# A change to a kernel

A Trainium2 kernel in raw Bass. Each change is traced through the code before it is run; then its result is given, and at the end why.

## The inputs

From the reference program:

~~~python
D_MODEL = 2048
BATCH = 1
SEQ = 256
DEPTH = 1
GRID_W = 64
CTX_LEN = 256
EPS = 1e-6
RWKV_HEADS = 16
RWKV_HEAD = 64
RWKV_DIM = RWKV_HEADS * RWKV_HEAD
DECAY_LORA = 96
AAA_LORA = 96
GATE_LORA = 256
N_DIR = 2
DECAY_SCALE = math.exp(-0.5)
LNX_EPS = 64e-5
MLA_HEADS = 16
Q_LORA = 512
KV_LORA = 512
QK_NOPE = 128
QK_ROPE = 64
V_HEAD = 128
ROPE_THETA = 10000.0
ATTN_SCALE = (QK_NOPE + QK_ROPE) ** -0.5
Q_BLOCK = 128
D_FF = 5632
CONV_W = 3
N_BRANCH = 2
RWKV_IN = 3 * RWKV_DIM + N_DIR * DECAY_LORA + N_DIR * AAA_LORA + GATE_LORA
MLA_IN = Q_LORA + KV_LORA + QK_ROPE
GATE_IN = N_BRANCH * D_MODEL
D_IN = RWKV_IN + MLA_IN + GATE_IN
RWKV_SPLITS = [RWKV_DIM, 2 * RWKV_DIM, 3 * RWKV_DIM,
               3 * RWKV_DIM + N_DIR * DECAY_LORA,
               3 * RWKV_DIM + N_DIR * (DECAY_LORA + AAA_LORA)]
DEPTH_2 = 2
D_MIX = D_MODEL
SSD_WIDTH = D_MIX // 2
SSD_HEAD_DIM = 64
SSD_HEADS = SSD_WIDTH // SSD_HEAD_DIM
SSD_GROUPS = 2
SSD_STATE = 128
SSD_CONV = 4
def setup_inputs(seed=0):
    out = dict(first_inputs(seed))
    for name, value in second_inputs(seed + 1).items():
        if name != "x":
            out[name + "_2"] = value
    return out
def setup_inputs(seed=0):
    import zlib
    import numpy as np
    out = dict(_drawn_inputs(seed))
    spreads = {}
    factors = {'norm_mix_pre': 4.386,
     'norm_mix_post': 7.419,
     'norm_ffn_pre': 6.316,
     'norm_ffn_post': 8.0,
     'rwkv_k_k': 6.653,
     'rwkv_k_a': 5.606,
     'rwkv_lnx_w': 8.0,
     'rwkv_lnx_b': 7.663,
     'mla_q_norm': 8.0,
     'mla_kv_norm': 8.0,
     'gate_b': 8.0,
     'ffn_conv_b': 8.0,
     'norm_w_2': 3.899,
     'ssd_conv_b_2': 4.838,
     'ssd_norm_w_2': 6.78,
     'cfm_conv_b_2': 8.0,
     'cfm_ln_w_2': 8.0,
     'cfm_ln_b_2': 8.0,
     'att_q_norm_w_2': 8.0,
     'att_k_norm_w_2': 8.0,
     'att_lambda_q1_2': 8.0,
     'att_lambda_k1_2': 8.0,
     'att_lambda_q2_2': 5.026,
     'att_lambda_k2_2': 3.764,
     'att_subln_w_2': 8.0,
     'ssd_d_2': 64.0}
    for name, (base, spread) in spreads.items():
        noise = np.random.default_rng([zlib.crc32(name.encode()), seed]).standard_normal(out[name].shape)
        drawn = base * np.exp(spread * noise) if base else spread * noise
        out[name] = __import__('jax').numpy.asarray(drawn.astype(out[name].dtype))
    for name, factor in factors.items():
        out[name] = (out[name] * factor).astype(out[name].dtype)
    return out
~~~

## The kernel

This version passes the check below. Parts that the changes do not touch are left out, as marked.

~~~python
import math
from contextlib import ExitStack, contextmanager
import numpy as np
import concourse.bass as bass
from concourse import mybir
F32 = mybir.dt.float32
ACT = mybir.ActivationFunctionType
ALU = mybir.AluOpType
AX = mybir.AxisListType.X
P = 128
T = 256
D = 2048
DC = D // P
EPS = 1e-6
R_DIM, R_HEADS, R_HEAD = 1024, 16, 64
RC = R_DIM // P
DLORA, GLORA = 96, 256
DECAY_SCALE = math.exp(-0.5)
LNX_EPS = 64e-5
M_HEADS, Q_LORA, KV_LORA, NOPE, ROPE, VH = 16, 512, 512, 128, 64, 128
ATTN_SCALE = (NOPE + ROPE) ** -0.5
FF = 5632
FB = FF // 512
FC = FF // P
DEPTH_2 = 2
S_HEADS, S_STATE = 16, 128
# ... lines 27 to 32 stand in the diff
    k, n = w.shape
    kp, npad = -(-k // 512) * 512, -(-n // 512) * 512
    if (kp, npad) != (k, n):
        wp = np.zeros((kp, npad), np.float32)
        wp[:k, :n] = w
        w = wp
    t = w.reshape(kp // 512, WK, P, npad // 512, 512).transpose(3, 0, 2, 1, 4)
    return t.reshape(-1, P, TILE)
def _columns(v):
    v = np.asarray(v)
    return v.reshape(-1, P).T
def _pack_weights(a):
    o = 3 * R_DIM
    w = a['w_in'][0]
    r_in = o + 2 * DLORA + 2 * DLORA + GLORA
    m_in = r_in + Q_LORA + KV_LORA + ROPE
    ada = a['w_ada'][0]
    out = []
    for j in range(4):
        out += [_tiles(ada[:, D + 512 * j:D + 512 * (j + 1)]), _tiles(ada[:, 512 * j:512 * (j + 1)])]
    kv = lambda n: _tiles(w[:, R_DIM + 512 * n:R_DIM + 512 * (n + 1)])
    out += [_tiles(w[:, 0:R_DIM]), kv(2), kv(1), _tiles(w[:, o:o + 4 * DLORA]), kv(3)]
    out += [_tiles(w[:, r_in:r_in + Q_LORA + KV_LORA])]
    uq = a['mla_w_uq'][0].reshape(Q_LORA, M_HEADS, NOPE + ROPE)
    ukv = a['mla_w_ukv'][0].reshape(KV_LORA, M_HEADS, NOPE + VH)
    for g in range(M_HEADS // 4):
# ... lines 59 to 65 stand in the diff
    for l in range(DEPTH_2):
        w = a['w_in_2'][l]
        xbc, s = 1024, 1024 + 1536
        z, x, bc = w[:, :xbc], w[:, xbc:xbc + 1024], w[:, xbc + 1024:s]
# ... lines 70 to 75 stand in the diff
    r_in = o + 4 * DLORA + GLORA
    m_in = r_in + Q_LORA + KV_LORA + ROPE
    kpe = w[:, m_in - ROPE:m_in]
    first = _tiles(w[:, R_DIM:R_DIM + 512])
    second = _tiles(np.concatenate([w[:, o + 4 * DLORA:r_in], kpe, kpe], 1))
    return np.stack([first, second], 1).reshape(8, P, TILE)
POOL_CHUNKS = (0,)
ARENA = 43480
COLS = [('w0', 2 * RC), ('a0', 2 * RC), ('k_k', RC), ('k_a', RC), ('r_k', RC), ('lnx_w', RC), ('lnx_b', RC),
        ('mu_r', RC), ('mu_kv', 2 * RC), ('mu_wa', 4), ('mu_g', 2), ('b_ada', 96),
        ('mix_pre', DC), ('mix_post', DC), ('ffn_pre', DC), ('ffn_post', DC),
        ('q_norm', 4), ('kv_norm', 4), ('gate_b', 2 * DC), ('conv_w', 3 * FC), ('conv_b', FC)]
# ... lines 88 to 176 left out
class Line:
    def __init__(self, sem):
        self.sem, self.count, self.turn = sem, {}, {}
    def _value(self, key):
        n = self.count.get(key, 0)
        if key in self.turn:
            i, per = self.turn[key]
            return i * per + n
        return n
    def up(self, eng, by=1):
        key = ('inc', id(eng))
        self.count[key] = self.count.get(key, 0) + by
        return by
    def now(self, eng):
        return self._value(('inc', id(eng)))
    def due(self, eng, by=1):
        key = ('wait', id(eng))
        self.count[key] = self.count.get(key, 0) + by
        return self._value(key)
@contextmanager
def turns(eng, n, per):
    with eng.Fori(0, n) as i:
        before = {}
        for line, k in per.items():
            for role in ('inc', 'wait'):
                key = (role, id(eng))
                before[line, key] = line.count.get(key, 0)
                line.turn[key] = (i, k)
        yield i
        for (line, key), was in before.items():
            moved = line.count.get(key, 0) - was
            assert moved in (0, per[line]), (line.sem, key, moved, per[line])
            if moved:
                line.count[key] = was + moved * n
            del line.turn[key]
def build_program(nc, A, out):
    ctx = ExitStack()
    with ctx:
        ring = ctx.enter_context(nc.sbuf_tensor("ring", [P, SLOTS, WK, 512], F32))
# ... lines 216 to 219 left out
        adac = ctx.enter_context(nc.sbuf_tensor("adac", [P, 96, 2], F32))
        small = ctx.enter_context(nc.sbuf_tensor("small", [P, 64], F32))
# ... lines 222 to 227 stand in the diff
        def line(name):
            return Line(ctx.enter_context(nc.semaphore(name)))
        def view(off, *dims):
            n = int(np.prod(dims))
            assert off + n <= ARENA, (off, dims)
            v = arena[:, off:off + n]
            if len(dims) == 1:
                return v
            names = "abcde"[:len(dims)]
            return v.rearrange(f"p ({' '.join(names)}) -> p {' '.join(names)}",
                               **{x: d for x, d in zip(names, dims)})
# ... lines 239 to 246 left out
        def K(name, i=0, n=1):
            at = COL[name][0]
            return col[:, at + i:at + i + n]
# ... lines 250 to 261 left out
        def stream_weights(sp):
            def load(n, s):
                sp.dma_start(ring[:, s].rearrange("p k n -> p (k n)"),
                                               A['weights'][n, :, :] if isinstance(n, int) else
                                               A['weights'][bass.ds(n, 1), :, :].rearrange("a p n -> p (a n)"))\
                    .then_inc(filled[s].sem, filled[s].up(sp, 16))
            def loads(first, n):
                with turns(sp, n // SLOTS, {slot_left: SLOTS, **{f: 16 for f in filled}}) as i:
                    for s in range(SLOTS):
                        sp.wait_ge(slot_left.sem, slot_left.due(sp))
# ... lines 272 to 274 left out
            sp.wait_ge(slot_left.sem, slot_left.due(sp))
            for n in range(SLOTS, ADA_TILES):
                sp.wait_ge(slot_left.sem, slot_left.due(sp))
# ... lines 278 to 294 left out
        class Banks:
# ... lines 296 to 298 left out
            def per(self, k=1):
                return {x: k for x in self.full + self.free}
        def column_block(pe, b, half, ktiles, moving, subs=((0, 128), (128, 128), (256, 128), (384, 128)), extra=None,
                         before=(), last_bank=None):
            pe.wait_ge(b.free[half].sem, b.free[half].due(pe))
            if extra:
                extra()
            for kt in range(ktiles):
# ... lines 307 to 309 left out
                for s, sub in enumerate(subs):
# ... lines 311 to 314 left out
                    for k in range(WK):
                        kc = kt * WK + k
# ... lines 317 to 325 left out
            mm.then_inc(b.full[half].sem, b.full[half].up(pe))
        def end_stage(eng):
            key = ('n', id(eng))
            stage_end.count[key] = stage_end.count.get(key, 0) + 1
            eng.sem_inc(stage_end.sem, 1)
            eng.wait_ge(stage_end.sem, 4 * stage_end.count[key])
        squared, summed, scaled, rooted = (line(f"rms_{x}") for x in ("squared", "summed", "scaled", "rooted"))
        def rms(X, chunks, width, feats, sq, rstd, bank=0):
# ... lines 334 to 369 left out
        spilled = line("spilled")
# ... lines 371 to 397 left out
        both = lambda kc: hh[:, :, kc, :]
        lat = lambda kc: hL[:, kc, :]
        def front_pe(p):
# ... lines 401 to 418 left out
            def piece(j, n):
# ... lines 420 to 424 left out
                for k in range(WK):
                    kc = 4 * j + k
# ... lines 427 to 482 left out
            a.dma_start(A['keep_h'], view(4096, DC * T)).then_inc(spilled.sem, spilled.up(a, 16))
            a.wait_ge(rest_in.sem, 32)
        def front_dve(v):
# ... lines 486 to 501 left out
            def columns(g, at):
                v.wait_ge(col_mm.sem, g + 1)
                bias = K('b_ada', at, 4).unsqueeze(2).to_broadcast([P, 4, 2])
# ... lines 505 to 559 left out
        def late_sums(v, first, last):
            for n in range(first, last):
                s, b, kt = n % LATE_SLOTS, n // 4, n % 4
                v.wait_ge(late_in[s].sem, late_in[s].due(v, 16))
                for k in range(WK):
                    c = csil[:, kt * WK + k, 1:2]
                    if kt == 0 and k == 0:
                        ins = V.tensor_scalar(part[:, b], late[:, s, k], c, None, ALU.mult)
                    else:
                        v.wait_ge(late_summed.sem, late_summed.now(v))
                        ins = V.scalar_tensor_tensor(part[:, b], late[:, s, k], c, part[:, b], ALU.mult, ALU.add)
# ... lines 571 to 712 left out
        def mla_pe(p):
            slot_of = {}
            def unit(g, u):
# ... lines 716 to 727 left out
                first = u in ("qr", "qn0", "kn0", "v0")
# ... lines 729 to 827 left out
        def mla_act(a):
            rw_loads(a)
            def unit_copy(g, u):
                a.wait_ge(unit_mm.sem, unit_made(g, u))
                S.copy(unit_into(g, u), ps[:, unit_bank(u), :]).then_inc(unit_act.sem, 1)
            def exps(g, h):
                b0 = score_banks(g, h)
                a.wait_ge(s_max.sem, 4 * g + h + 1)
                for qt in range(2):
                    ins = S.activation(pr[:, h % 2, qt], ps[:, b0 + qt, :], ACT.Exp,
                                       bias=mx[:, h % 2, 2 + qt:3 + qt], scale=ATTN_SCALE,
                                       accum_out=mx[:, h % 2, 4 + qt:5 + qt])
                ins.then_inc(s_exp.sem, 1)
# ... lines 841 to 929 left out
        RB = 20992
# ... lines 931 to 934 left out
        tok = view(RB + 5120, 2, 2, 512)
        MR = view(RB + 7168, 2, 8, 2, P)
        TR = view(RB + 11264, 2, 8, P)
        Gv = view(RB + 13312, 2, 512)
        U0, U = view(RB + 14336, 2, 512), view(RB + 15360, 2, 512)
        W6, W5 = view(RB + 20480, 2, 8, 64), view(RB + 15360, 2, 8, 32)
        St = view(RB + 16384, 2, RC, 64)
        Yx = view(RB + 17408, 2, 8, 64)
        pk, YTk = (view(RB + 18432 + 2048 * n, 32, 32)[0:64] for n in range(2))
        ptmp = view(RB + 21504, 256)[0:64]
        headT = view(RB + 18432, RC, P)[64:80]
        inv = view(RB + 19456, 2 * T)[64:80]
        fm, fr = view(RB + 21760, 2, 2, HF), view(RB + 21776, 2, 2, HF)
# ... lines 948 to 953 stand in the diff
            "tok_in mr_in tr_in g_in z5_in x5_in z6_in fin_in zero5 zero6 u0_in u_in s_in sr_in y_in "
            "v_mm v_in sq_in ss_mm root_in inv_in kkb_mm kk_in ones_in").split()}
        ev = {n: x.sem for n, x in L.items()}
        up_in, rw_zero, ring_free, v_kept = line("up_in"), line("rw_zero"), line("ring_free"), line("v_kept")
# ... lines 958 to 965 left out
        def rw_open_act(a):
            a.dma_start(A['keep_o'], view(0, DC * T)).then_inc(spilled.sem, spilled.up(a, 16))
            end_stage(a)
        def rw_loads(a):
            a.dma_start(A['keep_v'].rearrange("p (c t) -> p c t", c=RC), kv[:, RC:2 * RC, T:2 * T])\
                .then_inc(v_kept.sem, v_kept.up(a, 16))
            a.wait_ge(spilled.sem, spilled.due(a, 16))
            a.dma_start(upw[0:112].rearrange("p a b n -> p (a b n)"), A['lora_up'])\
                .then_inc(up_in.sem, up_in.up(a, 16))
            a.dma_start(headT.rearrange("p c t -> p (c t)"), A['head_rows']).then_inc(up_in.sem, up_in.up(a, 16))
        def rw_open_dve(v):
            end_stage(v)
            V.memset(St[:], 0.0).then_inc(rw_zero.sem, 1)
            V.memset(Yx[:], 0.0).then_inc(rw_zero.sem, 1)
            V.tensor_scalar(one_less, K('k_a', 0, RC), -1.0, 1.0, ALU.mult, ALU.add).then_inc(rw_zero.sem, 1)
# ... lines 981 to 986 stand in the diff
                sp.wait_ge(ev['p_in'], 2 * n + 2)
                for x in range(2):
                    for b in range(4):
                        o = 32 * b
# ... lines 991 to 996 stand in the diff
                sp.dma_start(scr_t, YTk.rearrange("p r s -> p (r s)")).then_inc(ev['y_out'], 16)
                sp.wait_ge(ev['y_out'], 32 * (n + 1))
                for x in range(2):
                    d = direction(n, x)
                    kept, other = (scr_y, scr_t) if d == 0 else (scr_t, scr_y)
                    for b in range(4):
                        o = 32 * b
                        sp.dma_start(px[o:o + 32, x, :, o:o + 32], blocks(kept, x, b)).then_inc(ev['unpacked'], 16)
                    for b in range(d, 3 + d):
# ... lines 1006 to 1011 stand in the diff
            def values():
                p.wait_ge(rw_zero.sem, 3)
# ... lines 1014 to 1023 left out
            def key_sums():
                for c in range(RC):
                    p.wait_ge(ev['sq_in'], c + 1)
                    mm = M.matmul(ps[64:80, 0, :], C('heads')[:, c * 16:(c + 1) * 16], ksq[:, c],
                                  start=(c == 0), stop=(c == RC - 1))
                mm.then_inc(ev['ss_mm'], 1)
            def key_norms(q, b0):
                p.wait_ge(ev['inv_in'], 1)
                for c in range(RC):
                    mm = M.matmul(ps[:, b0 + c // 2, c % 2 * T:(c % 2 + 1) * T], headT[:, c],
                                  inv[:, q * T:(q + 1) * T], start=True, stop=True)
                mm.then_inc(ev['kkb_mm'], 1)
            def decay_loras(n):
                s, hf, q, i, b = job(n)
# ... lines 1038 to 1070 left out
                    mm.then_inc(ev['p_mm'], 1)
            def turn_over(n):
# ... lines 1073 to 1078 stand in the diff
                        p.wait_ge(ev['sr_in'], 2 * (n - 1 - 4) + 2)
                    for x in range(2):
# ... lines 1081 to 1126 left out
            def key_values(n):
                emit = n >= 4
                for x in range(2):
                    p.wait_ge(ev['mr_in'], mr_count(n, 4 if emit else x + 1))
                    p.wait_ge(ev['tok_in'], 4 * n + 2)
                    for h in range(8):
# ... lines 1133 to 1138 stand in the diff
                px = PX[:, n % 2]
                for x in range(2):
# ... lines 1141 to 1163 left out
            def merge_64(n):
# ... lines 1165 to 1167 left out
                for x in range(2):
                    for h in range(8):
                        own = Yx[0:64, x, h] if direction(n, x) == 0 else px[0:64, x, h, 0:64]
# ... lines 1171 to 1176 stand in the diff
                        o = slice(h * 64, (h + 1) * 64)
                        if direction(n, x) == 0:
# ... lines 1179 to 1209 left out
            def chain(n):
# ... lines 1211 to 1215 left out
                for x in range(2):
                    p.wait_ge(ev['u0_in'], 2 * n + x + 1)
                    for h in range(8):
# ... lines 1219 to 1224 stand in the diff
                        for e in range(2):
                            at, h = slice((2 * c + e) * 64, (2 * c + e + 1) * 64), 4 * e + c
# ... lines 1227 to 1258 left out
            for n in range(JOBS):
# ... lines 1260 to 1277 left out
                    p.wait_ge(ev['g_in'], 2 * n + 2)
                    own_products(n + 1)
# ... lines 1280 to 1289 stand in the diff
            def key_squares():
                for c in range(RC):
                    S.activation(ksq[:, c], kv[:, c], ACT.Square, scale=K('k_k', c)).then_inc(ev['sq_in'], 1)
                a.wait_ge(ev['ss_mm'], 1)
                S.activation(inv, ps[64:80, 0, :], ACT.Sqrt).then_inc(ev['root_in'], 1)
            def gates(n):
                b = n % 2
                a.wait_ge(ev['w_mm'], n + 1)
                S.activation(KT[:, b].rearrange("p c t -> p (c t)"), ps[:, 0:2, :].rearrange("p b t -> p (b t)"),
                             ACT.Sigmoid).then_inc(ev['sig_in'], 1)
                a.wait_ge(ev['a_mm'], n + 1)
                S.activation(BT[:, b].rearrange("p c t -> p (c t)"), ps[:, 2:4, :].rearrange("p b t -> p (b t)"),
                             ACT.Sigmoid).then_inc(ev['a_in'], 1)
            def decays(n):
# ... lines 1304 to 1306 left out
                for x in range(2):
                    t = slice(x * P, (x + 1) * P)
                    first, last = (0, P) if direction(n, x) == 0 else (P, 0)
# ... lines 1310 to 1315 left out
                    ins = S.activation(fr[:, b, x], sums[:, x, :, last], ACT.Exp, scale=-DECAY_SCALE)
                ins.then_inc(ev['dec_in'], 1)
            def key_rates(n):
                s, hf, q, i, b = job(n)
                a.wait_ge(ev['a_in'], n + 1)
                for c in range(HF):
                    f = hf * HF + c
                    ins = S.activation(KT[:, b, c], BT[:, b, c], ACT.Identity, scale=K('k_a', f),
                                       bias=one_less[:, f:f + 1])
                ins.then_inc(ev['kd_in'], 1)
            def turned(n):
                for k in range(2):
                    for x in range(2):
                        a.wait_ge(ev['t_mm'], 4 * n + 2 * k + x + 1)
                        S.copy(tok[:, k, x], ps[:, 6 - 2 * k + x, :]).then_inc(ev['tok_in'], 1)
            def key_values(n):
                for x in range(2):
                    a.wait_ge(ev['g_mm'], 2 * n + x + 1)
                    S.copy(Gv[:, x], ps[:, (4 if n >= 4 else 6) + x, :]).then_inc(ev['g_in'], 1)
            def turn_inverse(n):
                a.wait_ge(ev['subst'], n + 1)
                S.copy(YTk.rearrange("p r s -> p s r"), pk).then_inc(ev['yt_in'], 1)
            def merges(n):
# ... lines 1339 to 1343 left out
                S.copy(W5[96:128], w5[96:128]).then_inc(ev['z5_in'], 1)
                a.wait_ge(ev['x5_mm'], n + 1)
                x5 = ps[:, 7, :].rearrange("p (x h t) -> p x h t", x=2, h=8)
                for x in range(2):
                    if direction(n, x) == 0:
                        S.copy(px[0:32, x, :, 32:64], x5[0:32, x])
                        S.copy(Yx[32:64, x, :, 0:32], x5[32:64, x])
                        ins = S.copy(px[64:96, x, :, 96:128], x5[64:96, x])
                    else:
                        S.copy(px[32:64, x, :, 0:32], x5[32:64, x])
                        S.copy(Yx[64:96, x, :, 32:64], x5[64:96, x])
                        ins = S.copy(px[96:128, x, :, 64:96], x5[96:128, x])
                ins.then_inc(ev['x5_in'], 1)
                reads_copy(n, 1)
                for x in range(2):
                    a.wait_ge(ev['z6_mm'], 2 * n + x + 1)
                    S.copy(W6[64:128, x], ps[64:128, 6 + x, :].rearrange("p (h t) -> p h t", h=8))\
                        .then_inc(ev['z6_in'], 1)
                for x in range(2):
                    a.wait_ge(ev['fin_mm'], 2 * n + x + 1)
                    src = ps[:, 6 + x, :].rearrange("p (h t) -> p h t", h=8)
                    if direction(n, x) == 0:
                        ins = S.copy(px[0:64, x, :, 64:128], src[0:64])
# ... lines 1367 to 1372 stand in the diff
                    a.wait_ge(ev['sr_mm'], 2 * (n - 4) + x + 1)
                    S.copy(y_acc[:, hf * HF:hf * HF + HF, x * P:(x + 1) * P],
                           ps[:, 4 + x, :].rearrange("p (c t) -> p c t", c=HF)).then_inc(ev['sr_in'], 1)
            def chain(n):
# ... lines 1377 to 1382 stand in the diff
            key_rates(0)
            for n in range(JOBS):
                more = n + 1 < JOBS
                turned(n)
                if more:
                    gates(n + 1)
# ... lines 1389 to 1420 left out
        def rw_dve(v):
            def step(ins):
                ins.then_inc(dve_step.sem, dve_step.up(v))
# ... lines 1424 to 1436 left out
            def own_keys(q, b0):
                v.wait_ge(ev['kkb_mm'], q + 1)
                for c in range(RC):
                    ins = V.scalar_tensor_tensor(kk_of[q][:, c], kv[:, c, q * T:(q + 1) * T], K('k_k', c),
                                                 ps[:, b0 + c // 2, c % 2 * T:(c % 2 + 1) * T], ALU.mult, ALU.mult)
                ins.then_inc(ev['kk_in'], 1)
# ... lines 1443 to 1453 left out
            def key_factors(n):
                s, hf, q, i, b = job(n)
                f = slice(hf * HF, hf * HF + HF)
                k, kt = kv[:, f, q * T:(q + 1) * T], KT[:, b]
                if q == 0:
# ... lines 1459 to 1464 stand in the diff
                    step(V.tensor_tensor(kt, kt, k, ALU.mult))
                    step(V.tensor_tensor(k_acc[:, f], k_acc[:, f], kt, ALU.add))
# ... lines 1467 to 1473 left out
                v.sem_inc(ev['kt_ready'], 1)
# ... lines 1475 to 1501 left out
            def substitute(n, rows):
# ... lines 1503 to 1505 left out
                for j in rows:
# ... lines 1507 to 1512 left out
                    ins = V.tensor_tensor(pk[:, 0:j, j + 1:32], pk[:, 0:j, j + 1:32], t, ALU.add)
                    if j < 30:
                        step(ins)
                    else:
                        ins.then_inc(ev['subst'], 1)
# ... lines 1518 to 1546 left out
            v.wait_ge(spilled.sem, spilled.due(v, 32))
# ... lines 1548 to 1602 left out
        def post_act(a):
            a.dma_start(view(4096, 2 * R_DIM), A['gate_up']).then_inc(g2_in.sem, g2_in.up(a, 16))
            a.dma_start(vx, A['keep_v'].rearrange("p (c t) -> p c t", c=RC)).then_inc(vx_in.sem, vx_in.up(a, 16))
            S.activation(gls[:], gl[:], ACT.Sigmoid).then_inc(po['gls'].sem, po['gls'].up(a))
# ... lines 1607 to 1617 left out
        def post_dve(v):
# ... lines 1619 to 1636 left out
            for c in range(RC):
                ins = V.tensor_scalar(yc[:, c], yc[:, c], K('lnx_w', c), K('lnx_b', c), ALU.mult, ALU.add)
                ins.then_inc(dve_step.sem, dve_step.up(v))
# ... lines 1640 to 1653 left out
        def clear_pool(g):
            nums = sorted(s.num for s in spent)
            at = 0
            while at < len(nums):
                to = at
                while to + 1 < len(nums) and nums[to + 1] == nums[to] + 1:
                    to += 1
# ... lines 1661 to 1670 stand in the diff
            with turns(eng, n_turns, {win.full[half]: 1, win.free[half]: 1}) as i:
                eng.wait_ge(win.full[half].sem, win.full[half].due(eng))
                copy(dst[:, bass.ds(i * 8 + 4 * half, 4), :],
                                              ps[:, 4 * half:4 * half + 4, 0:T])\
                    .then_inc(win.free[half].sem, win.free[half].up(eng))
                eng.wait_ge(win.free[half].sem, win.free[half].now(eng))
        def pairs(p, n, ktiles, moving, banks=None):
            banks = banks or win
            with turns(p, n, {**per_tiles(2 * ktiles), **banks.per()}):
                for h in range(2):
                    column_block(p, banks, h, ktiles, moving)
            took(p, 2 * ktiles, n)
        def merge_pe(p):
# ... lines 1684 to 1706 stand in the diff
                    a.sem_inc(bg.free[h].sem, bg.free[h].up(a))
        def merge_dve(v):
# ... lines 1709 to 1717 stand in the diff
                    v.wait_ge(gate_used.sem, gate_used.now(v))
            for g in range(4):
                v.wait_ge(gate_in.sem, gate_in.due(v))
                y, z = yb[:, DC + 4 * g:DC + 4 * g + 4], yb[:, 4 * g:4 * g + 4]
                V.tensor_tensor(y, y, gt[:, g % 2], ALU.mult).then_inc(gate_used.sem, gate_used.up(v))
                v.wait_ge(gate_used.sem, gate_used.now(v))
# ... lines 1724 to 1733 left out
        def wait(eng, name, n=1):
            eng.wait_ge(nb[name].sem, nb[name].due(eng, n))
        def root_table(a):
            S.activation(warm, K('gate_b', 0, 2), ACT.Square).then_inc(act_step.sem, act_step.up(a))
            a.wait_ge(act_step.sem, act_step.now(a))
            S.activation(warm, warm, ACT.Sqrt).then_inc(act_step.sem, act_step.up(a))
        def out_pe(p, ktiles, moving, before, second=None, squares=4):
# ... lines 1741 to 1752 left out
        def out_act(a):
            for b in range(4):
                a.wait_ge(bw.full[b % 2].sem, bw.full[b % 2].due(a))
# ... lines 1756 to 1761 left out
        def out_dve(v, into):
            for b in range(4):
                h = b % 2
                v.wait_ge(bw.full[h].sem, bw.full[h].due(v))
# ... lines 1766 to 1770 left out
                v.sem_inc(bw.free[h].sem, bw.free[h].up(v))
# ... lines 1772 to 1774 left out
                if b == 2:
                    v.sem_inc(nb["acc"].sem, nb["acc"].up(v))
            variance(v, rsx, ps[:, 0, 0:T])
        def variance(v, r, src):
            wait(v, "sum")
            V.tensor_scalar(r, src, 1.0 / D, EPS, ALU.mult, ALU.add).then_inc(nb["var"].sem, nb["var"].up(v))
# ... lines 1781 to 1794 left out
        def wout_pe(p):
            for h in range(2):
                p.wait_ge(bg.free[h].sem, bg.free[h].due(p))
            out_pe(p, 4, lambda kc: yb[:, kc, :], [lambda: p.wait_ge(yb_in.sem, yb_in.due(p))] * 4)
        def wout_act(a):
            a.dma_start(view(0, DC * T), A['x']).then_inc(x_back.sem, x_back.up(a, 16))
            wait(a, "coefs")
            a.wait_ge(x_back.sem, x_back.due(a, 16))
            for k in range(DC):
                ins = S.activation(hs[:, k, 0:T], xT[:, k], ACT.Copy, scale=cx2[:, k:k + 1])
            ins.then_inc(nb["xs"].sem, nb["xs"].up(a))
            out_act(a)
        def wout_dve(v):
            for h in range(2):
                v.sem_inc(bw.free[h].sem, bw.free[h].up(v))
            V.tensor_tensor(cg, adac[:, 32:48, 1], K('mix_post', 0, DC), ALU.mult).then_inc(dve_step.sem, dve_step.up(v))
            V.tensor_tensor(cd, adac[:, 80:96, 1], K('ffn_post', 0, DC), ALU.mult).then_inc(dve_step.sem, dve_step.up(v))
# ... lines 1812 to 1817 left out
            v.sem_inc(nb["coefs"].sem, nb["coefs"].up(v))
# ... lines 1819 to 1845 left out
        def ffn_act(a):
# ... lines 1847 to 1849 left out
            with turns(a, FB, {conv_ready: 1, gelu_ready: 1}) as i:
                a.wait_ge(conv_ready.sem, conv_ready.due(a))
                for s in range(4):
                    ins = S.activation(ge[:, s], cv[:, s], ACT.Gelu_apprx_tanh,
                                       bias=K('conv_b', 0, FC)[:, bass.ds(i * 4 + s, 1)])
                ins.then_inc(gelu_ready.sem, gelu_ready.up(a))
            out_act(a)
        def ffn_dve(v):
            for b in (bf, bw):
                for h in range(2):
                    v.sem_inc(b.free[h].sem, b.free[h].up(v))
# ... lines 1861 to 1866 left out
            v.sem_inc(nb["ff_acc"].sem, nb["ff_acc"].up(v))
# ... lines 1868 to 1937 left out
        def norm2_act(a, l):
# ... lines 1939 to 1941 left out
            for g in range(4):
                wait(a, "scaled")
                for c in range(4 * g, 4 * g + 4):
                    ins = S.activation(hB[:, c], hB[:, c], ACT.Copy, scale=K2(l, 'norm', c))
# ... lines 1946 to 2111 left out
        def mix_dve(v, l):
# ... lines 2113 to 2117 left out
            bias = over(K2(l, 'dt_b', 0, 16), 2, S_HEADS)
# ... lines 2119 to 2137 left out
            for n, c in enumerate(XORD):
# ... lines 2139 to 2145 left out
                for j in range(1, 4):
                    ins = V.scalar_tensor_tensor(dst[:, j:T], src[:, 0:T - j], K2(l, 's_conv_w', 12 * (3 - j) + c),
# ... lines 2148 to 2281 left out
                p.wait_ge(at['w_in'].sem, at['w_in'].due(p))
# ... lines 2283 to 2320 left out
        def att_act(a):
            def exps(h):
                a.wait_ge(at['s_max'].sem, at['s_max'].due(a))
                b = h % 2
                for c in range(2):
                    for qt, (lo, hi) in enumerate(((0, P), (P, P + T))):
                        n = 2 * c + qt
                        ins = S.activation(sa[:, b, c, lo:hi], sa[:, b, c, lo:hi], ACT.Exp,
                                           bias=small[:, 16 * b + 4 + n:16 * b + 5 + n], scale=1.0 / 8,
# ... lines 2330 to 2345 left out
        def att_dve(v, l):
# ... lines 2347 to 2371 left out
            def mix(h):
# ... lines 2373 to 2380 left out
                for qt, (lo, hi) in enumerate(((0, P), (P, P + T))):
# ... lines 2382 to 2385 left out
                    ins = V.scalar_tensor_tensor(wt[:, b, lo:hi], sa[:, b, 0, lo:hi], r[:, qt:qt + 1],
# ... lines 2387 to 2404 left out
            v.sem_inc(y_part.sem, y_part.up(v))
            v.sem_inc(y_part.sem, y_part.up(v))
# ... lines 2407 to 2427 left out
        def out2_dve(v, l):
            for b in range(4):
                h = b % 2
                v.wait_ge(bo.full[h].sem, bo.full[h].due(v))
# ... lines 2432 to 2434 left out
                v.sem_inc(bo.free[h].sem, bo.free[h].up(v))
                if l == 0:
# ... lines 2437 to 2440 left out
                    if b == 2:
                        v.sem_inc(nb["acc"].sem, nb["acc"].up(v))
            if l == 0:
                wait(v, "sq")
        stored = again("stored")
        def store_act(a):
            for b in range(4):
                wait(a, "x_new")
                a.dma_start(out[:, 4 * b * T:4 * (b + 1) * T], view(4 * b * T, 4 * T))\
                    .then_inc(stored.sem, stored.up(a, 16))
            a.wait_ge(stored.sem, stored.due(a, 64))
# ... lines 2452 to 2529 left out
def _inputs(a):
    a = {k: np.asarray(v) for k, v in a.items()}
    fm = lambda x: x.reshape(T, DC, P).transpose(2, 1, 0).reshape(P, DC * T)
    up = lambda w, w0: np.concatenate([w.transpose(1, 0, 2).reshape(DLORA, 2 * R_DIM), w0.reshape(1, 2 * R_DIM), np.zeros((15, 2 * R_DIM), np.float32)], 0)
    head_rows = (2 * np.arange(8)[None, :, None] + np.arange(P)[None, None, :] // 64 == np.arange(16)[:, None, None])
    return {
        'weights': _pack_weights(a), 'constants': _constants(), 'columns': _pack_columns(a),
        'columns_2': np.stack([_pack_columns_2(a, l) for l in range(DEPTH_2)], 1),
        'dt_w': np.stack([a['w_in_2'][l][:, 2560:2576].reshape(DC, P, S_HEADS).transpose(1, 0, 2)
                          for l in range(DEPTH_2)], 1),
# ... lines 2540 to 2545 stand in the diff
        'gate_up': a['rwkv_g2'][0].reshape(2, P, R_DIM).transpose(1, 0, 2).reshape(P, 2 * R_DIM),
    }
def kernel(**inputs):
# ... lines 2549 to 2552 left out
    aps = {k[3:]: nc.dram_tensor(k, v.shape, F32, kind="ExternalInput").ap() for k, v in arrays.items()}
    out = nc.dram_tensor("out_x", (P, DC * T), F32, kind="ExternalOutput").ap()
    build_program(nc, aps, out)
    r = run_bass_kernel_spmd(nc, [arrays], core_ids=[0])
    y = r.results[0]["out_x"].reshape(P, DC, T)
    return np.ascontiguousarray(y.transpose(2, 1, 0)).reshape(1, T, D)
~~~

## The check

Each version is built for the chip and then run in the instruction-level simulator with its race detector on. The run must end, and the outputs must be finite and agree with the reference within bounds. A version can fail by a data race, a semaphore race, a deadlock, NaN or inf, wrong values, a read of memory that it has not written, or a refusal by the build. The simulator fills memory that was never written with NaN and refuses most reads of bytes that still belong to an earlier tile.

## Change 1, to the kernel above

~~~diff
--- before.py
+++ after.py
@@ -27,6 +27,7 @@
 CFM_K = 31
 A_HEADS = 4
 SLOTS = 4
+GATE_EARLY = 16
 WK = 4
 TILE = WK * 512
 def _tiles(w):
@@ -59,7 +60,7 @@
         h = slice(4 * g, 4 * g + 4)
         out += [_tiles(x.reshape(512, -1)) for x in
                 (uq[:, h, NOPE:], uq[:, h, :NOPE], ukv[:, h, :NOPE], ukv[:, h, NOPE:])]
-    out += [_tiles(a['w_rwkv_proj'][0]), _tiles(a['w_mla_proj'][0]), _tiles(w[:, m_in:]), _tiles(a['w_out'][0])]
+    out += [_tiles(a['w_rwkv_proj'][0]), _tiles(a['w_mla_proj'][0]), _gate_tiles(w[:, m_in:]), _tiles(a['w_out'][0])]
     gate, val = _tiles(a['ffn_w_gate'][0]), _tiles(a['ffn_w_val'][0])
     out += [np.stack([gate.reshape(FB, 4, P, TILE), val.reshape(FB, 4, P, TILE)], 1).reshape(-1, P, TILE)]
     out += [_tiles(a['ffn_w_down'][0])]
@@ -70,6 +71,13 @@
         ca, cg, cz, q, k, v, az = (w[:, s + S_HEADS + 512 * n:s + S_HEADS + 512 * (n + 1)] for n in range(7))
         out += [_tiles(np.concatenate([ca, cg, bc, x, k, q, v, z, cz, az], 1)), _tiles(a['w_out_2'][l])]
     return np.concatenate(out, 0)
+def _gate_tiles(w):
+    t = _tiles(w).reshape(2 * D // 512, D // 512, P, TILE)
+    return np.concatenate([t[0:GATE_EARLY // 4, 2:4].reshape(-1, P, TILE), t[GATE_EARLY // 4:].reshape(-1, P, TILE)], 0)
+def _pack_gates(a):
+    m_in = a['w_in'][0].shape[1] - 2 * D
+    w = a['w_in'][0][0:D // 2, m_in:m_in + GATE_EARLY * P]
+    return w.reshape(2, WK, P, GATE_EARLY, P).transpose(3, 0, 2, 1, 4).reshape(2 * GATE_EARLY, P, WK * P)
 def _pack_front(a):
     o = 3 * R_DIM
     w = a['w_in'][0]
@@ -222,6 +230,7 @@
         arena = ctx.enter_context(nc.sbuf_tensor("arena", [P, ARENA], F32))
         ps = ctx.enter_context(nc.psum_tensor("ps", [P, 8, 512], F32))
         A = {**A, **{k: nc.dram_tensor(k, [P, DC * T], F32, kind="Internal").ap() for k in ("keep_h", "keep_o")},
+             'keep_g': nc.dram_tensor("keep_g", [P, GATE_EARLY * T], F32, kind="Internal").ap(),
              'keep_v': nc.dram_tensor("keep_v", [P, RC * T], F32, kind="Internal").ap(),
              **{k: nc.dram_tensor(k, [64, 1024], F32, kind="Internal").ap() for k in ("pack", "pack_y", "pack_t")}}
         V, S, G, M = nc.vector, nc.scalar, nc.gpsimd, nc.tensor
@@ -948,6 +957,12 @@
         ksq = view(RB + 7168, RC, 2 * T)
         kk_of = [view(0, RC, T), kv[:, 0:RC, 0:T]]
         one_less = small[:, 0:RC]
+        GATE_JOBS, PIECES = 4, 8
+        gate_w = view(RB + 11264, 4, WK, P)
+        gate_h = view(RB + 7168, 16, 2, P)
+        gate_part = view(3072, 2, 512)
+        piece_in = [line(f"gate_piece_in{k}") for k in range(4)]
+        gate_h_in, piece_mm, gate_out, gate_stored = (line(f"gate_{x}") for x in ("h_in", "piece_mm", "out", "stored"))
         L = {n: line(f"rw_{n}") for n in (
             "w_mm a_mm tri_mm p_mm t_mm mr_mm tr_mm g_mm z5_mm x5_mm z6_mm fin_mm u0_mm u_mm s_mm sr_mm y_mm "
             "sig_in a_in dec_in kd_in ab_ready kt_ready r_ready p_in pk_out pk_in subst yt_in y_out unpacked "
@@ -981,6 +996,22 @@
             v.wait_ge(rw_zero.sem, 3)
         def rw_sp(sp):
             scr, scr_y, scr_t = A['pack'], A['pack_y'], A['pack_t']
+            def load_pieces(n, first):
+                for j in range(first, first + 4):
+                    k = PIECES * n + j
+                    if k >= 4:
+                        sp.wait_ge(piece_mm.sem, k - 3)
+                    sp.dma_start(gate_w[:, j % 4].rearrange("p k n -> p (k n)"), A['gates'][k]).then_inc(piece_in[j % 4].sem, 16)
+            def store_gates(n):
+                for half in range(2):
+                    sp.wait_ge(gate_out.sem, 2 * n + half + 1)
+                    sp.dma_start(A['keep_g'][:, (2 * n + half) * 512:(2 * n + half + 1) * 512], gate_part[:, half])\
+                        .then_inc(gate_stored.sem, 16)
+            sp.wait_ge(rw_zero.sem, 3)
+            load_pieces(0, 0)
+            sp.wait_ge(spilled.sem, 32)
+            sp.wait_ge(ev['ss_mm'], 1)
+            sp.dma_start(gate_h[:, :, 1], A['keep_h'][:, 0:2048].rearrange("p (c t) -> p c t", c=16)).then_inc(gate_h_in.sem, 16)
             blocks = lambda m, x, b: m[x * 32 + b * 8:x * 32 + b * 8 + 8, :].rearrange("h (r s) -> r h s", r=32)
             for n in range(JOBS):
                 px = PX[:, n % 2]
@@ -991,6 +1022,11 @@
                         sp.dma_start(blocks(scr, x, b), px[o:o + 32, x, :, o:o + 32]).then_inc(ev['pk_out'], 16)
                 sp.wait_ge(ev['pk_out'], 128 * (n + 1))
                 sp.dma_start(pk.rearrange("p r s -> p (r s)"), scr).then_inc(ev['pk_in'], 16)
+                if 1 <= n <= GATE_JOBS:
+                    load_pieces(n - 1, 4)
+                    store_gates(n - 1)
+                if 1 <= n < GATE_JOBS:
+                    load_pieces(n, 0)
                 sp.wait_ge(ev['subst'], n + 1)
                 sp.dma_start(scr_y, pk.rearrange("p r s -> p (r s)")).then_inc(ev['y_out'], 16)
                 sp.wait_ge(ev['yt_in'], n + 1)
@@ -1006,6 +1042,7 @@
                         o, at = 32 * b, 32 * (b % 2)
                         sp.dma_start(Yx[o:o + 32, x, :, at:at + 32], blocks(other, x, b)).then_inc(ev['unpacked'], 16)
             sp.wait_ge(ring_free.sem, 1)
+        MIDST = ((0,), (1, 2), (3,), (4, 5), (6, 7))
         def rw_pe(p):
             vtok = lambda n, x, h: kv[:, RC + n % 2 * HF + h % 4,
                                       n // 4 * T + x * P + h // 4 * 64:n // 4 * T + x * P + h // 4 * 64 + 64]
@@ -1073,6 +1110,8 @@
                 p.wait_ge(ev['p_in'], 2 * n + 2)
                 p.wait_ge(ev['kt_ready'], n + 1)
                 for k, src in enumerate((BT, KT)):
+                    if k == 1 and 1 <= n <= GATE_JOBS:
+                        p.wait_ge(gate_out.sem, 2 * n)
                     if k == 1 and n - 1 == 2:
                         p.wait_ge(ev['kk_in'], 2)
                     if k == 1 and n - 1 >= 4:
@@ -1133,6 +1172,17 @@
                         mm = M.matmul(ps[:, (4 if emit else 6) + x, h * 64:(h + 1) * 64], MR[:, x, h, 0],
                                       vtok(n, x, h), start=True, stop=True)
                     mm.then_inc(ev['g_mm'], 1)
+            def gate_pieces(n, pieces):
+                for j in pieces if n < GATE_JOBS else ():
+                    if n == 0 and j == 0:
+                        p.wait_ge(gate_h_in.sem, 16)
+                    p.wait_ge(piece_in[j % 4].sem, 16 * ((PIECES * n + j) // 4 + 1))
+                    for k in range(WK):
+                        c = j % 2 * WK + k
+                        o = ps[:, 4 + j // 4, j // 2 % 2 * T:(j // 2 % 2 + 1) * T]
+                        mm = M.matmul(o.rearrange("p (s t) -> p s t", s=2), gate_w[:, j % 4, k], gate_h[:, 2 * c:2 * c + 2, 1],
+                                      start=(c == 0), stop=(c == 2 * WK - 1))
+                    mm.then_inc(piece_mm.sem, 1)
             def merge_32_first(n):
                 p.wait_ge(ev['p_in'], min(2 * n + 4, 2 * JOBS))
                 p.wait_ge(ev['unpacked'], 16 * 14 * (n + 1))
@@ -1171,6 +1221,7 @@
                         mm = M.matmul(ps[64:128, 6 + x, h * 64:(h + 1) * 64], px[0:64, x, h, 64:128], own,
                                       start=True, stop=True)
                     mm.then_inc(ev['z6_mm'], 1)
+                gate_pieces(n, MIDST[2])
                 for x in range(2):
                     p.wait_ge(ev['z6_in'], 2 * n + x + 1)
                     for h in range(8):
@@ -1219,6 +1270,7 @@
                         o = slice(h * 64, (h + 1) * 64)
                         mm = M.matmul(ps[:, 6 + x, o], px[:, x, h], U0[:, x, o], start=True, stop=True)
                     mm.then_inc(ev['u_mm'], 1)
+                gate_pieces(n, MIDST[4])
                 for x in range(2):
                     p.wait_ge(ev['u_in'], 2 * n + x + 1)
                     for c in range(HF if s < 3 else 0):
@@ -1280,10 +1332,13 @@
                 state_values(n, 0)
                 state_reads(n, 0)
                 merge_32_first(n)
+                gate_pieces(n, MIDST[0])
                 state_values(n, 1)
                 merge_32_second(n)
+                gate_pieces(n, MIDST[1])
                 state_reads(n, 1)
                 merge_64(n)
+                gate_pieces(n, MIDST[3])
                 chain(n)
             p.sem_inc(ring_free.sem, 1)
         def rw_act(a):
@@ -1367,6 +1422,14 @@
                     else:
                         ins = S.copy(px[64:128, x, :, 0:64], src[64:128])
                     ins.then_inc(ev['fin_in'], 1)
+                gate_copy(n, 0)
+            def gate_copy(n, half):
+                if n >= GATE_JOBS:
+                    return
+                if n > 0:
+                    a.wait_ge(gate_stored.sem, 16 * 2 * n)
+                a.wait_ge(piece_mm.sem, PIECES * n + 4 * half + 4)
+                S.copy(gate_part[:, half], ps[:, 4 + half, :]).then_inc(gate_out.sem, 1)
             def reads_copy(n, x):
                 s, hf, q, i, b = job(n)
                 if q == 1 and i == 0:
@@ -1377,6 +1440,7 @@
                 for x in range(2):
                     a.wait_ge(ev['u_mm'], 2 * n + x + 1)
                     S.copy(U[:, x], ps[:, 6 + x, :]).then_inc(ev['u_in'], 1)
+                gate_copy(n, 1)
             key_squares()
             gates(0)
             decays(0)
@@ -1459,6 +1523,8 @@
                     step(V.tensor_tensor(kt, kt, k, ALU.mult))
                     V.tensor_tensor(kt, kt, tC, ALU.mult).then_inc(dve_step.sem, dve_step.up(v))
                 elif i == 0:
+                    if n == GATE_JOBS + 1:
+                        v.wait_ge(gate_stored.sem, 16 * 2 * GATE_JOBS)
                     step(V.tensor_tensor(k_acc[:, f], kt, k, ALU.mult))
                     V.tensor_tensor(kt, k_acc[:, f], tC, ALU.mult).then_inc(dve_step.sem, dve_step.up(v))
                 else:
@@ -1661,10 +1727,11 @@
                 g.sem_clear(range(nums[at], nums[to] + 1))
                 at = to + 1
             end_stage(g)
-        back_in = line("back_in")
+        back_in, parts_in, gate_sum = line("back_in"), line("parts_in"), line("gate_sum")
         oX, hX = view(8192, DC, T), view(12288, DC, T)
         yb = view(RB, 2 * DC, T)
         gt = view(RB + 8192, 2, 4, T)
+        gp = view(RB + 10240, GATE_EARLY, T)
         bg = Banks("gates")
         gate_in, gate_used, yb_in = line("gate_in"), line("gate_used"), line("yb_in")
         def drain(eng, copy, half, n_turns, dst):
@@ -1684,23 +1751,32 @@
             pairs(p, 2, 2, lambda kc: yR[:, kc, :])
             p.wait_ge(back_in.sem, back_in.due(p, 32))
             pairs(p, 2, 4, lambda kc: oX[:, kc, :])
-            pairs(p, 4, 4, lambda kc: hX[:, kc, :], bg)
+            pairs(p, GATE_EARLY // 8, 2, lambda kc: hX[:, 2 * WK + kc, :], bg)
+            pairs(p, 4 - GATE_EARLY // 8, 4, lambda kc: hX[:, kc, :], bg)
         def merge_act(a):
             a.dma_start(view(8192, DC * T), A['keep_o']).then_inc(back_in.sem, back_in.up(a, 16))
             a.dma_start(view(12288, DC * T), A['keep_h']).then_inc(back_in.sem, back_in.up(a, 16))
+            a.wait_ge(gate_stored.sem, 16 * 2 * GATE_JOBS)
+            a.dma_start(gp.rearrange("p c t -> p (c t)"), A['keep_g']).then_inc(parts_in.sem, 16)
             a.sem_inc(win.free[0].sem, win.free[0].up(a))
             drain(a, S.copy, 0, 2, yb)
             drain(a, S.copy, 0, 2, yb[:, DC:])
+            a.sem_inc(bg.free[0].sem, bg.free[0].up(a))
             a.wait_ge(gate_used.sem, gate_used.due(a, 2))
-            for h in range(2):
-                a.sem_inc(bg.free[h].sem, bg.free[h].up(a))
-            with turns(a, 4, {**bg.per(), gate_in: 2, gate_used: 2}) as i:
+            with turns(a, 2, {gate_in: 2, gate_sum: 2}) as i:
+                for h in range(2):
+                    a.wait_ge(gate_sum.sem, gate_sum.due(a))
+                    for s in range(4):
+                        ins = S.activation(gt[:, h, s], gt[:, h, s], ACT.Sigmoid,
+                                           bias=K('gate_b', 0, 2 * DC)[:, bass.ds(i * 8 + (4 * h + s), 1)])
+                    ins.then_inc(gate_in.sem, gate_in.up(a))
+            with turns(a, 2, {**bg.per(), gate_in: 2, gate_used: 2}) as i:
                 for h in range(2):
                     a.wait_ge(bg.full[h].sem, bg.full[h].due(a))
                     a.wait_ge(gate_used.sem, gate_used.due(a))
                     for s in range(4):
                         ins = S.activation(gt[:, h, s], ps[:, 4 * h + s, 0:T], ACT.Sigmoid,
-                                           bias=K('gate_b', 0, 2 * DC)[:, bass.ds(i * 8 + (4 * h + s), 1)])
+                                           bias=K('gate_b', 0, 2 * DC)[:, bass.ds(i * 8 + (GATE_EARLY + 4 * h + s), 1)])
                         if s == 3:
                             ins.then_inc(gate_in.sem, gate_in.up(a))
                             a.wait_ge(gate_in.sem, gate_in.now(a))
@@ -1709,9 +1785,15 @@
             v.sem_inc(win.free[1].sem, win.free[1].up(v))
             drain(v, V.tensor_copy, 1, 2, yb)
             drain(v, V.tensor_copy, 1, 2, yb[:, DC:])
-            v.sem_inc(gate_used.sem, gate_used.up(v, 4))
-            with turns(v, 2, {gate_in: 2, gate_used: 2}) as i:
+            v.sem_inc(bg.free[1].sem, bg.free[1].up(v))
+            v.wait_ge(parts_in.sem, 16)
+            with turns(v, 2, {**bg.per(), gate_in: 2, gate_used: 2, gate_sum: 2}) as i:
                 for h in range(2):
+                    v.wait_ge(bg.full[h].sem, bg.full[h].due(v))
+                    V.tensor_tensor(gt[:, h], ps[:, 4 * h:4 * h + 4, 0:T], gp[:, bass.ds(i * 8 + 4 * h, 4), :], ALU.add)\
+                        .then_inc(gate_sum.sem, gate_sum.up(v))
+                    v.wait_ge(gate_sum.sem, gate_sum.now(v))
+                    v.sem_inc(bg.free[h].sem, bg.free[h].up(v))
                     v.wait_ge(gate_in.sem, gate_in.due(v))
                     y = yb[:, bass.ds(i * 8 + 4 * h, 4), :]
                     V.tensor_tensor(y, y, gt[:, h], ALU.mult).then_inc(gate_used.sem, gate_used.up(v))
@@ -2540,6 +2622,7 @@
         'x': fm(a['x'][0]), 'ctx': fm(a['ctx'][0]),
         'c': np.stack([a['c_ctx'].reshape(DC, P).T, a['c'][0].reshape(DC, P).T], 2).reshape(P, 2 * DC),
         'front': _pack_front(a),
+        'gates': _pack_gates(a),
         'ada_late': _tiles(a['w_ada'][0][:, 2 * D:]),
         'lora_up': np.concatenate([up(a['rwkv_w2'][0], a['rwkv_w0'][0]), up(a['rwkv_a2'][0], a['rwkv_a0'][0])], 1),
         'head_rows': head_rows.astype(np.float32).reshape(16, 8 * P),
~~~

### Trace

1. Hunks in order.
   - `GATE_EARLY = 16`; `_gate_tiles` replaces `_tiles` for the gate weights; `_pack_gates` is new.
   - `keep_g` is a new DRAM tensor.
   - `gate_w`, `gate_h`, `gate_part` are new arena views; the `piece_in`, `gate_h_in`, `piece_mm`, `gate_out`, `gate_stored` semaphores are new.
   - `rw_sp` gains piece loads, stores and the `gate_h` load.
   - `MIDST` and `gate_pieces` add PE matmuls in banks 4 and 5; `turn_over` gains a wait on `gate_out`.
   - `gate_copy` on ACT reads banks 4 and 5; `key_factors` on DVE waits on `gate_stored`.
   - `merge_pe`, `merge_act` and `merge_dve` split the gates into two phases, with `gp`, `parts_in`, `gate_sum`; `gate_used`, `bg.full`, `bg.free` are reworked.
   - `_inputs` gains `gates`.

2. Packing. `w.reshape(2, WK, P, 16, P).transpose(3, 0, 2, 1, 4)` gives 32 pieces, index 2·column + kt. Piece `8n + j` has column `4n + j//2` and kt `j%2`, and the matmul uses `c = j % 2 * WK + k`, output bank `4 + j//4`, half `j//2 % 2`. Job 0 covers columns 0..3, job 3 columns 12..15. The store offset `(2n + half)*512` equals 256·column. `_gate_tiles` yields 4·2 + 4·4 = 24 tiles; `pairs` takes 2·2·2 = 8 and then 2·2·4 = 16. These agree. How the streamer's total is formed is in left-out lines.

3. Arena. `gate_w` covers RB+11264..13312, exactly `TR`. `gate_h` covers RB+7168..11264, exactly `MR`, and only index 1 of its pair dimension is written. Do the ksq reads finish first? `ksq` is at the same place, and `sp.wait_ge(ev['ss_mm'], 1)` follows the last `key_sums` matmul, so that closes. For n < 4 `key_values` reads only `MR[:, x, h, 0]`. The writers of MR and TR are left out. `gate_part` is 3072..4096, under the keep_o spill; SP waits `spilled` at 32, the total of both spills (16 + 16), before loading `gate_h`, and ACT's copy waits for pieces that need `gate_h_in`.

4. Piece flow. Job 0: pieces 0..3 are loaded before the loop, with `piece_in` at 16 each. `load_pieces(0, 4)` runs in SP iteration 1, waiting `piece_mm` 1..4. PE piece 4 waits `piece_in[0]` for 16·(4//4+1) = 32. Can SP iteration 1 reach that load while PE is in job 0? It needs `p_in` 4, which PE's `merge_32_first(0)` already demands, and `pk_out`, then issues the loads. `store_gates(0)` then waits `gate_out` 1 and 2, produced by ACT in merges(0) and chain(0); PE delivers pieces 0..3 before the `fin` matmuls and pieces 6,7 after the `u` matmuls. No cycle appears in these lines. Job 3: piece 31 waits `piece_in[3]` for 16·8 = 128, and eight loads went to that slot. The last stores bring `gate_stored` to 8·16 = 128, which matches `16 * 2 * GATE_JOBS`.

5. Banks 4 and 5. `turned` copies banks 4 and 5 for k = 1, and PE waits `g_in` 2n+2 before the pieces; those copies are later in ACT's order, and the Trainium skill (PSUM page) gives ScalarE a strict FIFO queue. Two groups share each bank one after the other: j = 0,1 close before j = 2 starts with `start=True`, so cleared bits harm nothing. Could another group open between pieces in the same bank? The banks of `state_values`, the state update and `key_norms(1, ...)` are in left-out lines; the old wait `kk_in` 2 in `turn_over` hints that the norms of q = 1 touch these banks in job 2. That stays open and is not used for the verdict.

6. The reuse waits. `turn_over(n)` waits `gate_out` 2n for n in 1..4, which are the copies of jobs 0..n−1. ACT makes the last of them in `chain(n-1)`, before `turned(n)`. This closes if `turn_over(n)` is issued after chain(n−1); the call is left out.

7. `merge_act` against `merge_dve`, first entry. ACT, in order:
   - `drain` twice;
   - `a.sem_inc(bg.free[0].sem, ...)`;
   - `a.wait_ge(gate_used.sem, gate_used.due(a, 2))`, an unchanged line that asks for `gate_used` >= 2, since no earlier ACT wait is counted on this line;
   - then `with turns(a, 2, {gate_in: 2, gate_sum: 2})`, where `gate_in` is first incremented.

   DVE, in order: `drain` twice, `bg.free[1]`, `parts_in` 16, then turn 0, h = 0: wait `bg.full[0]` 1, add into `gt`, `gate_sum` becomes 1, `bg.free[0]` is incremented, then `v.wait_ge(gate_in.sem, gate_in.due(v))` asks for 1.

   Who brings `gate_used` to 2? The old code had `v.sem_inc(gate_used.sem, gate_used.up(v, 4))` before the loop; the diff deletes it. The remaining increments are the multiply `V.tensor_tensor(y, y, gt[:, h], ALU.mult).then_inc(gate_used.sem, ...)` and the one in the `for g in range(4)` loop. Each stands after a `gate_in` wait in DVE's stream.

8. Can `gate_in` rise from elsewhere? Its two increments are both in `merge_act`, after the `gate_used` wait. `gate_used` and `gate_in` are created in the merge block itself, so no earlier stage can have raised them. The left-out lines after DVE's `for g` loop come later in DVE's stream than the blocked wait. The values stand at `gate_used` = 0, `gate_in` = 0, `gate_sum` = 1. ACT waits for 2, DVE for 1, and neither can move. PE can fill the second block of half 0 because `bg.free[0]` reached 2, then stops for half 1, whose `bg.free[1]` stays at 1. The cycle holds on every schedule.

9. Second phase of the merge, behind the cycle. PE fills each half four times: DVE takes 1 and 2, ACT should take 3 and 4. ACT's `bg.full[h].due(a)` counts per engine, and ACT has had no wait on `bg.full`, so its two turns ask for 1 and 2, values already reached in the first phase. That would let ACT read the banks before or during PE's third write. It is a second fault, but the cycle of step 7 sits in front of it. `bg.free` totals 1 + 2 + 2 = 5 per half; PE uses four and `wout_pe` waits for the fifth, which agrees.

10. Remaining places. `gp` is RB+10240..14336, ending at arena offset 35328 < 43480, and does not meet `gt` (RB+8192..10240). DVE's add takes one PSUM input and one SBUF input, which the Trainium skill's PSUM page allows (at most one tensor input from PSUM). Whether `spent` includes `gate_stored` is left out; a clear there would also stall ACT. Eleven new semaphores join an unseen total.

11. Weighing. The cycle between ACT's `gate_used` >= 2 and DVE's `gate_in` >= 1 is certain once the merge is reached, because the deleted credit of 4 was the only earlier source. The early `bg.full` wait lies behind it. An earlier bank conflict in banks 4 and 5 is possible only through left-out lines. The forecast is a hang at the start of the gate phase.

Verdict before the run: it deadlocks (chance of passing: 3 in 100).

### Result

The version failed with a data race.

~~~text
PsumBankConflict: PSUM bank conflict (core 0): PE WRITE(ps) and the earlier Activation READ(ps) both use PSUM bank 5, partitions 0-31, and nothing orders them: the earlier instruction is Activation instruction #345 and engine PE is only synchronized with Activation instructions through #344.
Prior Instruction I-10250 : ACT TensorCopy wait:S[gate_piece_mm]>=24 out=[dt.float32@arena_set+3584:[[43480, 128], [1, 512]]] in=[dt.float32@ps_set+2560:[[4096, 128], [1, 512]]]  update:S[gate_out]++1
Current Instruction I-3333 :  PE Matmult out=[dt.float32@ps_set+2560:[[4096, 128], [1, 256]]] in=[dt.float32@arena_set+2823424:[[43480, 16], [1, 256]], dt.float32@arena_set+2822912:[[43480, 16], [1, 128]]] start_tensor_calc=True stop_tensor_calc=True tile_size=(32, 128) tile_position=(64, 0) 
~~~

## Trying a fix

PE's write is `key_norms(1, 2)`: its inputs start at partition 64, offset 40704, the second half of `inv`, and 40192, `headT[:, 6]`; block 6 goes to bank 5. ACT's `S[gate_piece_mm]>=24` is `gate_copy(2, 1)`, 8*2+4+4. PE had therefore passed job 2's last piece, yet `gate_out` 6 is first awaited in `turn_over(3)`, after the norms. The added pieces and copy in bank 5 set this off. The repair must put that copy before the norms; `key_norms` is the printed writer. Steps 7 and 9 hold further missing order: ACT's `gate_used` 2 precedes any possible increment, and its later `bg.full` waits ask for 1 and 2 instead of 3 and 4. Both are mended after the first ACT gate loop.

~~~diff
--- before.py
+++ after.py
@@ -1067,4 +1067,6 @@
             def key_norms(q, b0):
                 p.wait_ge(ev['inv_in'], 1)
+                if q == 1:
+                    p.wait_ge(gate_out.sem, 6)
                 for c in range(RC):
                     mm = M.matmul(ps[:, b0 + c // 2, c % 2 * T:(c % 2 + 1) * T], headT[:, c],
@@ -1763,5 +1765,4 @@
             drain(a, S.copy, 0, 2, yb[:, DC:])
             a.sem_inc(bg.free[0].sem, bg.free[0].up(a))
-            a.wait_ge(gate_used.sem, gate_used.due(a, 2))
             with turns(a, 2, {gate_in: 2, gate_sum: 2}) as i:
                 for h in range(2):
@@ -1771,4 +1772,7 @@
                                            bias=K('gate_b', 0, 2 * DC)[:, bass.ds(i * 8 + (4 * h + s), 1)])
                     ins.then_inc(gate_in.sem, gate_in.up(a))
+            a.wait_ge(gate_used.sem, gate_used.due(a, 2))
+            for h in range(2):
+                a.wait_ge(bg.full[h].sem, bg.full[h].due(a, 2))
             with turns(a, 2, {**bg.per(), gate_in: 2, gate_used: 2}) as i:
                 for h in range(2):
~~~

The norms now follow `gate_copy(2, 1)`, whose pieces precede them in PE's order, so the wait adds no cycle. ACT's second gate loop asks `bg.full` for 3 and 4 per half and `gate_used` for 3 to 6, matching the two buffers. The remaining risk is in left-out lines: `spent` may clear `gate_stored` before `merge_act` waits on it, the DMA into `gp` may meet live data, or another job may use these banks. Chance of passing: 66 in 100.

The patched version passed the check.

The run confirms that the wait for `gate_out` 6 ends the reported race and that the merge then completes; no run tested the merge hunks alone, and the patched version was not run on a chip. The patch cures the fault. It gives up the overlap of the norms with `gate_copy(2, 1)`; a wait just before c = 6, the first block in bank 5, would keep part of that. The calls that place `turn_over(3)` after the norms are left out, but the message agrees with that order: a PE that had passed its wait for `gate_out` 6 would be synchronized through instruction #345, and it is synchronized only through #344.

## Why change 1 failed

The deciding rule is the message's: a PE write after an ACT read of one bank, on the same 32-partition quadrant, needs an order. The Trainium skill's PSUM page says such an overlap raises `PSUM_COLLISION` and spoils the read. The matmul can also overwrite gate sums not yet copied, so a chip can give wrong values. Bank 4 is covered, because `gate_copy(2, 0)` precedes the U copies that PE awaits. Before the change no gate copy read bank 5.

The trace in hindsight. Step 5 reached the place and left it: "That stays open and is not used for the verdict." Step 6 then checked `turn_over` alone as a later user of the banks. The printed `kk_in` 2 wait, placed before the k = 1 transposes of job 3, suggests that the norms of q = 1 occupy bank 4 or 5 until then, and the only new PE wait on `gate_out` stood in that same spot.

The cycle of steps 7 and 8 is sound by the code but was not run; it lies in the merge, after job 2. Step 11's forecast of a hang was therefore wrong: the race in job 2 ends the run before the merge is reached. Step 9's second fault also holds by the code and was not run. The patched version mends both. Step 10's "Eleven new semaphores" should be ten.

To carry over. When a change puts new matmul sums into idle PSUM banks, list every later writer of those banks, one-off ones included, and check that each is ordered after the new copy. A wait for the copy itself does that, and so does a wait for a later compute instruction of the same in-order engine, as the U copies do for bank 4; a wait for an earlier copy on that engine does not.
